# A change to a kernel

A Trainium2 kernel in raw Bass. Each change is traced through the code before it is run; then its result is given, and at the end why.

## The inputs

From the reference program:

~~~python
D_MODEL = 1024
BATCH = 1
SEQ = 512
DEPTH = 1
HEAD_DIM = 64
N_HEADS = 8
N_KV_HEADS = 2
GROUP = N_HEADS // N_KV_HEADS
WINDOW = 128
BLOCK = 128
ATTN_SCALE = HEAD_DIM ** -0.5
ATTN_WIDTH = N_HEADS * HEAD_DIM
KV_WIDTH = N_KV_HEADS * HEAD_DIM
CONV_GROUPS = 8
CONV_WIDTH = CONV_GROUPS * 64
CONV_K = 3
IN_WIDTH = ATTN_WIDTH + 2 * KV_WIDTH + 3 * CONV_WIDTH + 2 * D_MODEL
D_FF = 2816
FFN_CONV_K = 3
NORM_EPS = 1e-5
DEPTH_2 = 2
CHUNK = 64
MIX_WIDTH = D_MODEL
ATT_HEADS = 8
ATT_HEAD_DIM = 64
ATT_WIDTH = ATT_HEADS * ATT_HEAD_DIM
LEFT_CHUNKS = 8
BAND = (LEFT_CHUNKS + 1) * CHUNK
REL_CLIP = 256
RET_HEADS = 4
RET_HEAD_DIM = 128
RET_WIDTH = RET_HEADS * RET_HEAD_DIM
SPLIT_WIDTHS = (ATT_WIDTH, ATT_WIDTH, ATT_WIDTH, ATT_WIDTH,
                RET_WIDTH, RET_WIDTH, RET_WIDTH, RET_WIDTH)
IN_WIDTH_2 = sum(SPLIT_WIDTHS)
EPS = 1e-6
ROPE_BASE = 10000.0
NEG_INF = -1e30
_drawn_inputs = setup_inputs
def setup_inputs(seed=0):
    out = dict(first_inputs(seed))
    for name, value in second_inputs(seed + 1).items():
        if name != "x":
            out[name + "_2"] = value
    return out
def setup_inputs(seed=0):
    import zlib
    import numpy as np
    out = dict(_drawn_inputs(seed))
    spreads = {}
    factors = {'sinks': 7.599, 'ffn_norm': 2.922, 'rel_bias_2': 8.0, 'final_gain_2': 2.867}
    for name, (base, spread) in spreads.items():
        noise = np.random.default_rng([zlib.crc32(name.encode()), seed]).standard_normal(out[name].shape)
        drawn = base * np.exp(spread * noise) if base else spread * noise
        out[name] = __import__('jax').numpy.asarray(drawn.astype(out[name].dtype))
    for name, factor in factors.items():
        out[name] = (out[name] * factor).astype(out[name].dtype)
    return out
~~~

## The kernel

This version passes the check below. Parts that the changes do not touch are left out, as marked.

~~~python
from contextlib import ExitStack
import numpy as np
import concourse.bass as bass
from concourse import mybir
F32 = mybir.dt.float32
F32R = mybir.dt.float32r
I32 = mybir.dt.int32
ALU = mybir.AluOpType
ACT = mybir.ActivationFunctionType
P = 128
SEQ = 512
NB = SEQ // P
# ... lines 13 to 31 left out
def emptied(u):
    return u + 1 if u < DOWN else u - IN2 + DOWN + 8 + 1
# ... lines 34 to 58 left out
):
# ... lines 60 to 76 left out
    factor = keep("factor", [P, SEQ], F32)
# ... lines 78 to 140 left out
    cos_t = at("cos_t", [P, SEQ], F32, 92)
# ... lines 142 to 144 left out
    straight = at("straight", [P, SEQ], F32, 76)
    swapped = at("swapped", [P, SEQ], F32, 78)
# ... lines 147 to 173 left out
    unit_done = sem("unit_done")
    bank_empty = sem("bank_empty")
# ... lines 176 to 220 left out
    swap_ready = sem("swap_ready")
    straight_ready = sem("straight_ready")
# ... lines 223 to 257 left out
    def first_slot(u):
        return 2 * (u - 18)
# ... lines 260 to 297 left out
        for layer in range(LAYERS):
# ... lines 299 to 308 left out
    def _(pe):
# ... lines 310 to 318 left out
        def operands_wait(u):
            pe.wait_ge(lo_ready, u + 1)
            if u >= 4:
                pe.wait_ge(bank_empty, emptied(u - 4))
        def project(u, phase, order=tuple(range(KT)), middle=None, hi=x_hi, lo=x_lo, ready=x_ready,
# ... lines 324 to 335 left out
            done.then_inc(unit_done, 1)
# ... lines 337 to 408 left out
        def slot1(s):
            attention_slot(s, 0, blocks1, query1, key1, value1, soft1, turned1)
        for u in range(IN1, BRANCH):
# ... lines 412 to 416 left out
            project(u, 0, wait=u == 0, middle=(lambda u=u: slot1(first_slot(u))) if attends else None)
            if attends:
                slot1(first_slot(u) + 1)
# ... lines 420 to 426 left out
        for u in range(BRANCH, OUT1):
# ... lines 428 to 434 left out
            products(u, aux[u % 4][:], range(4, 8), [conv_hi[:, k, :] for k in range(4)],
                     [conv_lo[:, k, :] for k in range(4)], True, True).then_inc(unit_done, 1)
# ... lines 437 to 444 left out
        for u in range(DOWN, IN2):
            panel, c = divmod(u - DOWN, 2)
            pe.wait_ge(lo_ready, u + 1)
            for j in (2 * panel, 2 * panel + 1):
                half, k = j // 11, 2 * (j % 11)
                if half == 1 and k == 0 and c == 0:
                    pe.wait_ge(bank_empty, emptied(DOWN - 1))
# ... lines 452 to 457 left out
            done.then_inc(unit_done, 1)
# ... lines 459 to 462 left out
        for layer in range(LAYERS):
# ... lines 464 to 499 left out
            for i in range(32):
                u = u0 + i
                def slot(s, i=i, layer=layer):
                    if s % 2 == 0 and 9 <= s // 2 <= 12 or s % 2 == 0 and 21 <= s // 2 <= 24:
                        t = s // 2 - 9 if s // 2 <= 12 else s // 2 - 21 + 4
                        pe.wait_ge(bank_empty, emptied(u0 + s // 2 - 1))
                        if t == 4:
                            pe.wait_ge(mixed_read, 16 * (layer + 2))
                        if t != 0:
                            pe.wait_ge(v_ready, 1 + 8 * layer + t)
                        turn_v(v2_raw[:, (s // 2 - 1) % 2, :], t, aux[3])
                    if ATT2 <= s < ATT2 + 19:
                        if s == ATT2 + 3:
                            pe.wait_ge(v_ready, 1 + 8 * layer + 4)
                        slot2(s - ATT2)
                    if s >= 43:
                        if s == 49:
                            pe.wait_ge(v_ready, 1 + 8 * layer + 8)
                        ret_slot(s - 43)
                order = tuple(DOWN_ORDER) if layer == 0 else tuple(range(KT))
                project(u, 2 + layer, order=order, wait=i == 0, middle=lambda i=i: slot(2 * i))
                slot(2 * i + 1)
# ... lines 522 to 545 left out
    def _(act):
# ... lines 547 to 564 left out
        def split(u):
            if u >= UNITS:
                return
            n = u // 2
            act.wait_ge(raw_loaded[n % 2], 32 * (n // 2 + 1))
            if u >= 4:
                act.wait_ge(unit_done, u - 3)
            act.activation(w_hi[:, u % 4, :, :], raw[:, n % 2, :, (u % 2) * P:(u % 2 + 1) * P],
                           ACT.Copy).then_inc(hi_ready, 1)
        def input_tile(n, k, gain, two=False):
            act.activation(x_hi[:, k, :], h[:, k, :], ACT.Copy, scale=gain).then_inc(x_hi_ready, 1)
            square(n, k, two)
        def square(n, k, two=False):
            if n >= 1:
                act.wait_ge(sq_added, n)
            if two:
                act.activation(squares[:, 1, :], h[:, k, :], ACT.Square,
                               scale=cols[:, C_FIN + k:C_FIN + k + 1])
            act.activation(squares[:, 0, :], h[:, k, :], ACT.Square).then_inc(sq_ready, 1)
        def norm_root(index, norms):
            act.wait_ge(norm_inverted, index + 1)
            act.activation(r_tok[:, 0:norms, :], r_tok[:, 0:norms, :], ACT.Sqrt).then_inc(root_ready, 1)
        def spread(index, target):
            act.wait_ge(factor_spread, index + 1)
            act.activation(target[:], aux[3][:], ACT.Copy).then_inc(factor_ready, 1)
        def exps(i, n, soft, sink=None):
            for half in range(2):
                act.wait_ge(peak_ready, 2 * i + half + 1)
                negative = neg_peak[:, i % 2, half:half + 1]
                if sink is not None:
                    head = sink + half
                    act.activation(sink_exp[:, i % 2, half:half + 1], sink_cols[:, head:head + 1],
                                   ACT.Exp, bias=negative)
                block = soft(i, half, n * P)
                act.activation(block, block, ACT.Exp, bias=negative,
                               accum_out=total[:, i % 2, half:half + 1]).then_inc(exp_ready, 1)
        def copy_turned(i, half, n, turned):
            act.wait_ge(probs_turned, 2 * i + half + 1)
            if i >= 1:
                act.wait_ge(mixed, i)
            act.activation(turned[:, half, 0:n * P], aux[2][:, 0:n * P], ACT.Copy)\
                .then_inc(turned_ready, 1)
        def attention_slot(s, first, blocks, soft, turned, sink):
            if 2 <= s < 18:
                copy_turned(first + s - 2, 0, blocks(s - 2), turned)
            if s < 16:
                exps(first + s, blocks(s), soft, sink(s))
            if 2 <= s < 18:
                copy_turned(first + s - 2, 1, blocks(s - 2), turned)
        for u in range(4):
            split(u)
        act.wait_ge(cols_ready, 1)
        for k in range(KT):
            act.wait_ge(h_ready, k + 1)
            input_tile(k, k, cols[:, C_MIX + k:C_MIX + k + 1])
        norm_root(0, 1)
        spread(0, factor)
        blocks1 = lambda s: min(s % NB + 1, 2)
        def slot1(s):
            attention_slot(s, 0, blocks1, soft1, turned1, lambda s: 2 * (s // NB))
        def attn_round(t):
            act.wait_ge(mixed_read, 4 * t + 4)
            act.activation(attn_hi[:, t, :], q1[:, t, :], ACT.Copy).then_inc(attn_hi_ready, 1)
        for u in range(IN1, BRANCH):
# ... lines 629 to 634 stand in the diff
            if u < 6:
                act.wait_ge(bank_empty, u + 1)
                row = q1[:, u, :] if u < 4 else k_raw[:] if u == 4 else v_raw[:]
                if u == 4:
                    steps.then(act.activation(row, row, ACT.Identity, bias=bias))
                    steps.settle()
                    for g in range(2):
                        for half in range(2):
                            done = act.activation(k_twice[64 * half:64 * half + 64, g, :],
                                                  k_raw[64 * g:64 * g + 64, :], ACT.Copy)
                    done.then_inc(biased, 1)
                else:
                    act.activation(row, row, ACT.Identity, bias=bias).then_inc(biased, 1)
            if u == 7:
                act.wait_ge(v_turned, 1)
                turned_v = aux[3][:].rearrange("p (b g d) -> p b g d", b=NB, g=2)
                act.activation(v_twice[:, :, :, 0:64], turned_v, ACT.Copy)
                act.activation(v_twice[:, :, :, 64:128], turned_v, ACT.Copy).then_inc(v_ready, 1)
            if u in (10, 11, 16, 17):
                act.wait_ge(bank_empty, u + 1)
                act.activation(cx[:, u % 2, :], cx[:, u % 2, :], ACT.Identity, bias=bias)\
                    .then_inc(biased, 1)
            if u in (11, 12, 17, 18):
# ... lines 658 to 665 stand in the diff
            m = u - BRANCH
            for g in range(2):
                tile = 8 * g + m
                if g == 0 and u == BRANCH:
                    act.wait_ge(bank_empty, BRANCH)
                done = act.activation(gates[:, tile, :], gates[:, tile, :], ACT.Sigmoid,
                                      bias=cols[:, C_BIN + 18 + tile:C_BIN + 19 + tile])
            done.then_inc(gate_ready, 1)
            act.wait_ge(unit_done, u + 1)
            split(u + 4)
            act.wait_ge(merge_made, m + 1)
            act.activation(merged_hi[:, m, :], gates[:, m, :], ACT.Copy).then_inc(merged_hi_ready, 1)
        for u in range(OUT1, UP):
            m = u - OUT1
            act.wait_ge(unit_done, u + 1)
            split(u + 4)
            act.wait_ge(bank_empty, u + 1)
            input_tile(KT + m, m, cols[:, C_FFN + m:C_FFN + m + 1])
        norm_root(1, 1)
        def ff_tile(m):
            i, part = divmod(m, 4)
            tile = 2 * i + part % 2 + (FT if part >= 2 else 0)
            return i, part, tile, (gate_y if part < 2 else val_y)[:, part % 2, :]
        def start_tile(m):
            i, part, tile, target = ff_tile(m)
            act.wait_ge(bank_empty, UP + m + 1)
            if i:
                act.wait_ge(g_made if part < 2 else g_ready, 2 * i - 1 + part % 2)
            act.activation(target, up_in[:, m % 2, 2:SEQ + 2], ACT.Copy,
                           scale=taps[:, 88 + tile:89 + tile]).then_inc(conv_started, 1)
        def finish_tile(m):
            i, part, tile, target = ff_tile(m)
            if part < 2:
                act.wait_ge(up_made, m + 1)
                act.activation(target, target, ACT.Silu).then_inc(silu_ready, 1)
            else:
                k = 2 * i + part - 2
                act.wait_ge(g_made, k + 1)
                act.activation(g_hi[:, k, :], target, ACT.Copy).then_inc(g_hi_ready, 1)
        for u in range(UP, DOWN):
            act.wait_ge(unit_done, u + 1)
            split(u + 4)
            if u == UP:
                spread(1, factor)
            start_tile(u - UP)
            if u > UP:
                finish_tile(u - UP - 1)
        finish_tile(DOWN - UP - 1)
        act.wait_ge(g_ready, FT)
        act.dma_start(turns_i[:], positions_2.rearrange("(a s) -> a s", a=1).to_broadcast((P, SEQ)))\
            .then_inc(pos_loaded, 16)
        for u in range(DOWN, IN2):
            act.wait_ge(unit_done, u + 1)
            split(u + 4)
            if u == DOWN + 7:
                act.wait_ge(angle_ready, 2)
                act.activation(sin_t[:], sin_t[:], ACT.Sin).then_inc(rotary_ready, 1)
                act.activation(cos_t[:], cos_t[:], ACT.Sin).then_inc(rotary_ready, 1)
            panel, c = divmod(u - DOWN, 2)
            if panel in (5, 10):
                for ch in range(2):
                    n = (0 if panel == 5 else 4) + 2 * c + ch
                    k = DOWN_ORDER[n]
                    act.wait_ge(bank_empty, DOWN + n + 1)
                    input_tile(2 * KT + n, k, gg[:, k:k + 1], two=True)
        blocks2 = lambda s: s % NB + 1
        for layer in range(LAYERS):
            u0 = IN2 + LAYER_UNITS * layer
            def slot2(s, layer=layer):
                attention_slot(s, 16 + 16 * layer, blocks2, soft2, turned2, lambda s: None)
            def ret_norm(head, layer=layer):
                act.wait_ge(ret_read, 4 * layer + head + 1)
                act.activation(squares[:, head % 2, :], rq[:, head, :], ACT.Square)\
                    .then_inc(ret_squared, 1)
            def ret_root(head, layer=layer):
                act.wait_ge(ret_inverted, 4 * layer + head + 1)
                act.activation(r_tok[:, 0, :], r_tok[:, 0, :], ACT.Sqrt).then_inc(ret_root_ready, 1)
            def slot(s, layer=layer):
                if ATT2 <= s < ATT2 + 19:
                    slot2(s - ATT2)
                r = s - 43
                if 4 <= r <= 16 and r % 4 == 0:
                    ret_norm(r // 4 - 1)
                if r >= 7 and (r - 7) % 4 == 0:
                    ret_root((r - 7) // 4)
            act.wait_ge(unit_done, u0)
            if layer == 0:
                act.wait_ge(band_stored, 16)
            src = bass.AP(band_rows.tensor, 8 * layer * (BAND + 1), [[1, P], [BAND + 1, 8], [1, SEQ]])
            act.dma_start(rel[:], src).then_inc(rel_loaded, 16)
            if layer == 0:
                act.dma_start(decay[:].rearrange("p h s -> p (h s)"),
# ... lines 758 to 780 stand in the diff
                        act.wait_ge(rotated, 8 * layer + i - 12)
# ... lines 782 to 788 stand in the diff
                    act.activation(gate2[:, u % 4, :], gate2[:, u % 4, :], ACT.Silu)\
                        .then_inc(silu_ready, 1)
                if i >= 25:
                    t = i - 25
                    act.wait_ge(y_made, 8 * layer + t + 1)
                    act.activation(y_hi[:, t, :], gate2[:, (u - 1) % 4, :], ACT.Copy)\
                        .then_inc(y_hi_ready, 1)
            act.wait_ge(y_made, 8 * layer + 8)
            act.activation(y_hi[:, 7, :], gate2[:, (u0 + 31) % 4, :], ACT.Copy).then_inc(y_hi_ready, 1)
            for i in range(8):
                u = u0 + 32 + i
                act.wait_ge(unit_done, u + 1)
                split(u + 4)
                act.wait_ge(bank_empty, emptied(u))
                n = (3 + layer) * KT + i
                if layer < LAYERS - 1:
                    input_tile(n, i, cols[:, C_GAIN + KT + i:C_GAIN + KT + i + 1])
                else:
                    square(n, i)
                    if i >= 1:
                        act.wait_ge(out_turned, i)
                        act.activation(out_rows[:, :, (i - 1) * P:i * P],
                                       aux[(i - 1) % 2][:].rearrange("p (b d) -> p b d", b=NB), ACT.Copy)\
                            .then_inc(out_copied, 1)
        act.wait_ge(out_turned, KT)
        act.activation(out_rows[:, :, (KT - 1) * P:], aux[1][:].rearrange("p (b d) -> p b d", b=NB),
                       ACT.Copy).then_inc(out_copied, 1)
        norm_root(4, 1)
    @block.vector
    def _(dve):
        steps = Steps(dve, vector_step)
        def split(u):
            if u >= UNITS:
                return
            n = u // 2
            dve.wait_ge(hi_ready, u + 1)
            if u >= 4:
                dve.wait_ge(unit_done, u - 3)
            dve.tensor_tensor(w_lo[:, u % 4, :, :], raw[:, n % 2, :, (u % 2) * P:(u % 2 + 1) * P],
                              w_hi[:, u % 4, :, :].bitcast(F32), ALU.subtract).then_inc(lo_ready, 1)
        def input_rest(n, k, gain):
            dve.wait_ge(x_hi_ready, n + 1)
            dve.scalar_tensor_tensor(x_lo[:, k, :], h[:, k, :], gain, x_hi[:, k, :].bitcast(F32),
                                     ALU.mult, ALU.subtract).then_inc(x_ready, 1)
        def invert_norm(index, eps, two=False):
            dve.wait_ge(norm_summed, index + 1)
            steps.then(dve.tensor_scalar(r_tok[:, 0, :], aux[3][:, 0:NB], eps, None, ALU.add))
            steps.settle()
            if two:
                steps.then(dve.scalar_tensor_tensor(r_tok[:, 1, :], r_tok[:, 0, :], EPS2,
                                                    aux[3][:, NB:2 * NB], ALU.mult, ALU.add))
                steps.settle()
            norms = slice(0, 2 if two else 1)
            dve.reciprocal(r_tok[:, norms, :], r_tok[:, norms, :]).then_inc(norm_inverted, 1)
        def make_diagonal(which):
            for b in range(NB):
                done = dve.tensor_scalar(diagonal[:, b, :], ident[:], r_tok[:, which, b:b + 1], None,
                                         ALU.mult)
            done.then_inc(diagonal_ready, 1)
        def apply_factor(u, target, scale=None):
            if scale is None:
                dve.tensor_tensor(target, main[u % 4][:], factor[:], ALU.mult).then_inc(bank_empty, 1)
            else:
                dve.scalar_tensor_tensor(target, main[u % 4][:], scale, factor[:], ALU.mult, ALU.mult)\
                    .then_inc(bank_empty, 1)
        def soften(i, n, table, scale, start, soft):
# ... lines 855 to 861 left out
            for half in range(2):
                dve.wait_ge(peaked, 2 * i + half + 1)
                dve.tensor_scalar(neg_peak[:, i % 2, half:half + 1], peak[:, i % 2, half:half + 1],
                                  -1.0, None, ALU.mult).then_inc(peak_ready, 1)
# ... lines 866 to 872 left out
        def normalise(i, n, soft, with_sink):
# ... lines 874 to 881 left out
            for half in range(2):
                block = soft(i, half, n * P)
                dve.tensor_scalar(block, block, share[:, i % 2, half:half + 1], None, ALU.mult)\
                    .then_inc(probs_ready, 1)
        dve.wait_ge(vec_turned, 1)
        steps.then(dve.tensor_copy(cols[:], aux[0][:, 0:N_COLS]))
        steps.then(dve.tensor_copy(taps[:], aux[0][:, 128:260]))
        steps.settle()
        dve.tensor_tensor(gg[:], cols[:, C_FIN:C_FIN + KT], cols[:, C_GAIN:C_GAIN + KT], ALU.mult)\
            .then_inc(cols_ready, 1)
        for k in range(KT):
            dve.wait_ge(x_turned, k + 1)
            dve.tensor_copy(h[:, k, :], main[k % 4][:]).then_inc(h_ready, 1)
            if k < 4:
                split(k)
            if k >= 1:
                dve.wait_ge(h_ready, k)
                input_rest(k - 1, k - 1, cols[:, C_MIX + k - 1:C_MIX + k])
        dve.wait_ge(h_ready, KT)
        input_rest(KT - 1, KT - 1, cols[:, C_MIX + KT - 1:C_MIX + KT])
        dve.wait_ge(bias_loaded, 16)
        dve.tensor_copy(band[:, 0:383], bias_rows[:, 129:512])
        dve.tensor_copy(band[:, 383:BAND], bias_rows[:, 512:513].to_broadcast((16, 256)))
        dve.memset(band[:, BAND:BAND + 1], 0.0).then_inc(band_ready, 1)
        invert_norm(0, EPS1)
        dve.wait_ge(root_ready, 1)
        make_diagonal(0)
        def slot1(s):
            if s < 16:
                n = min(s % NB + 1, 2)
                table = window[:, 256 - n * P:256]
                soften(s, n, lambda half: table, 0.125,
                       lambda half: sink_cols[:, 2 * (s // NB) + half:2 * (s // NB) + half + 1], soft1)
            if 1 <= s < 17:
                normalise(s - 1, min((s - 1) % NB + 1, 2), soft1, True)
            if 3 <= s < 19:
                read_mixed(s - 3, (s - 3) // NB, (s - 3) % NB, q1)
        def attn_rest(t):
            dve.wait_ge(attn_hi_ready, t + 1)
            dve.tensor_tensor(attn_lo[:, t, :], q1[:, t, :], attn_hi[:, t, :].bitcast(F32),
                              ALU.subtract).then_inc(attn_ready, 1)
        def convolve(t, slot):
            bias_b = cols[:, C_BIN + 6 + t:C_BIN + 7 + t]
            bias_c = cols[:, C_BIN + 10 + t:C_BIN + 11 + t]
            tap = lambda j: cols[:, C_CONV + 4 * j + t:C_CONV + 4 * j + t + 1]
            dve.wait_ge(biased, 6 + t + 1)
            if t:
                dve.wait_ge(conv_hi_ready, t)
            else:
                dve.wait_ge(ident_ready, 2)
            steps.then(dve.scalar_tensor_tensor(conv_in[:, 2:], cc[:, slot, :], bias_c, cx[:, slot, :],
                                                ALU.add, ALU.mult))
            steps.settle()
            steps.then(dve.tensor_scalar(conv_f[:], conv_in[:, 2:], tap(2), None, ALU.mult))
            for j in (1, 0):
                steps.settle()
                steps.then(dve.scalar_tensor_tensor(conv_f[:], conv_in[:, j:SEQ + j], tap(j), conv_f[:],
                                                    ALU.mult, ALU.add))
            steps.settle()
            dve.scalar_tensor_tensor(conv_f[:], cb[:, slot, :], bias_b, conv_f[:], ALU.add, ALU.mult)\
                .then_inc(conv_made, 1)
            dve.wait_ge(conv_made, t + 1)
            dve.wait_ge(conv_hi_ready, t + 1)
            dve.tensor_tensor(conv_lo[:, t, :], conv_f[:], conv_hi[:, t, :].bitcast(F32),
                              ALU.subtract).then_inc(conv_ready, 1)
        dve.wait_ge(factor_ready, 1)
# ... lines 948 to 953 stand in the diff
                       cb[:, 0, :], cb[:, 1, :], cc[:, 0, :], cc[:, 1, :], cx[:, 0, :], cx[:, 1, :]]
            target = targets[u] if u < 12 else targets[u - 6] if u < 18 else gates[:, u - 18, :]
            apply_factor(u, target)
            if u in (11, 12, 17, 18):
# ... lines 958 to 965 stand in the diff
            m = u - BRANCH
            dve.wait_ge(unit_done, u + 1)
            split(u + 4)
            dve.wait_ge(gate_ready, m + 1)
            steps.then(dve.tensor_tensor(gates[:, m, :], main[u % 4][:], gates[:, m, :], ALU.mult))
            dve.tensor_tensor(gates[:, 8 + m, :], aux[u % 4][:], gates[:, 8 + m, :], ALU.mult)\
                .then_inc(bank_empty, 1)
            steps.settle()
            dve.wait_ge(bank_empty, u + 1)
            dve.tensor_tensor(gates[:, m, :], gates[:, m, :], gates[:, 8 + m, :], ALU.add)\
                .then_inc(merge_made, 1)
            dve.wait_ge(merge_made, m + 1)
            dve.wait_ge(merged_hi_ready, m + 1)
            dve.tensor_tensor(merged_lo[:, m, :], gates[:, m, :], merged_hi[:, m, :].bitcast(F32),
                              ALU.subtract).then_inc(merged_ready, 1)
        def add_residual(u, k, bank):
            dve.tensor_tensor(h[:, k, :], bank, h[:, k, :], ALU.add).then_inc(bank_empty, 1)
        for u in range(OUT1, UP):
            m = u - OUT1
            dve.wait_ge(unit_done, u + 1)
            split(u + 4)
            add_residual(u, m, main[u % 4][:])
            if m >= 1:
                input_rest(KT + m - 1, m - 1, cols[:, C_FFN + m - 1:C_FFN + m])
        dve.wait_ge(bank_empty, UP)
        input_rest(2 * KT - 1, KT - 1, cols[:, C_FFN + KT - 1:C_FFN + KT])
        invert_norm(1, EPS1)
        dve.wait_ge(root_ready, 2)
        make_diagonal(0)
        def ff_tile(m):
            i, part = divmod(m, 4)
            tile = 2 * i + part % 2 + (FT if part >= 2 else 0)
            return part, 2 * i + part - 2, tile, (gate_y if part < 2 else val_y)[:, part % 2, :]
        def convolve_ff(m):
            part, k, tile, target = ff_tile(m)
            dve.wait_ge(bank_empty, UP + m + 1)
            dve.wait_ge(conv_started, m + 1)
            steps.then(dve.scalar_tensor_tensor(target, up_in[:, m % 2, 1:SEQ + 1],
                                                taps[:, 44 + tile:45 + tile], target, ALU.mult, ALU.add))
            steps.settle()
            dve.scalar_tensor_tensor(target, up_in[:, m % 2, 0:SEQ], taps[:, tile:tile + 1], target,
                                     ALU.mult, ALU.add).then_inc(up_made, 1)
            if part >= 2:
                dve.wait_ge(up_made, m + 1)
                dve.wait_ge(silu_ready, k + 1)
                dve.tensor_tensor(target, target, gate_y[:, part % 2, :], ALU.mult).then_inc(g_made, 1)
        def gated_rest(m):
            part, k, tile, target = ff_tile(m)
            if part >= 2:
                dve.wait_ge(g_made, k + 1)
                dve.wait_ge(g_hi_ready, k + 1)
                dve.tensor_tensor(g_lo[:, k, :], target, g_hi[:, k, :].bitcast(F32), ALU.subtract)\
                    .then_inc(g_ready, 1)
        for u in range(UP, DOWN):
            m = u - UP
            dve.wait_ge(unit_done, u + 1)
            if m == 0:
                split(u + 4)
                dve.wait_ge(factor_ready, 2)
                dve.wait_ge(ident_ready, 3)
            if m >= 2:
                dve.wait_ge(up_made, m - 1)
            apply_factor(u, up_in[:, m % 2, 2:SEQ + 2])
            if m > 0:
                split(u + 4)
# ... lines 1031 to 1036 left out
        def take_turns(coarse):
            steps.settle()
            steps.then(dve.tensor_scalar(turns_f[:], angle[:], 1.0 / (2 * np.pi * coarse), None, ALU.mult))
# ... lines 1040 to 1043 left out
            for part in two_pi_parts(coarse):
                steps.settle()
                steps.then(dve.scalar_tensor_tensor(angle[:], turns_f[:], -part, angle[:],
                                                    ALU.mult, ALU.add))
        def rotary_step(step):
            if step == 0:
# ... lines 1050 to 1053 left out
                steps.then(dve.tensor_scalar(angle[:], angle[:], consts[:, 0:1], None, ALU.mult))
            elif step < 4:
                take_turns((2.0 ** 18, 2.0 ** 9, 1.0)[step - 1])
            else:
# ... lines 1058 to 1061 left out
                dve.tensor_scalar(sin_t[:], angle[:], consts[:, 1:2], None, ALU.mult)\
                    .then_inc(angle_ready, 1)
                steps.then(dve.tensor_scalar(turns_f[:], angle[:], -1.0, None, ALU.mult))
# ... lines 1065 to 1067 left out
                dve.tensor_scalar(cos_t[:], turns_f[:], -1.0, float(np.float32(np.pi / 2)),
                                  ALU.mult, ALU.add).then_inc(angle_ready, 1)
        for u in range(DOWN, IN2):
            dve.wait_ge(unit_done, u + 1)
            split(u + 4)
            panel, c = divmod(u - DOWN, 2)
            if DOWN + 2 <= u < DOWN + 7:
                rotary_step(u - DOWN - 2)
            if panel in (5, 10):
                for ch in range(2):
                    n = (0 if panel == 5 else 4) + 2 * c + ch
                    add_residual(u, DOWN_ORDER[n], (aux if panel == 5 else main)[2 * c + ch][:])
                for ch in range(2):
                    n = (0 if panel == 5 else 4) + 2 * c + ch
                    k = DOWN_ORDER[n]
                    dve.wait_ge(bank_empty, DOWN + n + 1)
                    input_rest(2 * KT + n, k, gg[:, k:k + 1])
        for layer in range(LAYERS):
            u0 = IN2 + LAYER_UNITS * layer
            def slot2(s, layer=layer):
                i = 16 + 16 * layer + s
                t, b = divmod(s, NB)
                if s < 16:
                    soften(i, b + 1, lambda half: rel[:, 2 * t + half, (b + 1) * P - 1::-1], 1.0,
                           lambda half: NO_MAX, soft2)
                if 1 <= s < 17:
                    normalise(i - 1, (s - 1) % NB + 1, soft2, False)
                if 3 <= s < 19:
                    read_mixed(i - 3, (s - 3) // NB, (s - 3) % NB, q2)
            def ret_slot(r, layer=layer):
                n = 16 * layer + r
                if r < 16:
                    head, j = divmod(r, NB)
                    dve.wait_ge(ret_scored, n + 1)
                    if r >= 2:
                        dve.wait_ge(ret_mixed, n - 1)
                    width = SEQ - j * P
                    dve.tensor_tensor(decayed[:, r % 2, 0:width], aux[r % 2][:, 0:width],
                                      decay[:, head, 0:width], ALU.mult).then_inc(ret_decayed, 1)
                if r >= 4 and r % 4 == 0 and r <= 16:
                    head = r // 4 - 1
                    dve.wait_ge(ret_mixed, 16 * layer + r)
                    dve.tensor_copy(rq[:, head, :], aux[2][:]).then_inc(ret_read, 1)
                if r >= 6 and (r - 6) % 4 == 0:
                    head = (r - 6) // 4
                    dve.wait_ge(ret_summed, 4 * layer + head + 1)
                    steps.then(dve.tensor_scalar(r_tok[:, 0, :], aux[3][:, 0:NB], 8.0, EPS2,
                                                 ALU.mult, ALU.add))
                    steps.settle()
                    dve.reciprocal(r_tok[:, 0, :], r_tok[:, 0, :]).then_inc(ret_inverted, 1)
                if r >= 7 and (r - 7) % 4 == 0:
                    head = (r - 7) // 4
                    dve.wait_ge(ret_root_ready, 4 * layer + head + 1)
                    for b in range(NB):
                        done = dve.tensor_scalar(diagonal[:, b, :], ident[:], r_tok[:, 0, b:b + 1], None,
                                                 ALU.mult)
                    done.then_inc(ret_diagonal, 1)
                if r >= 8 and (r - 8) % 4 == 0:
                    head = (r - 8) // 4
                    dve.wait_ge(ret_spread, 4 * layer + head + 1)
                    dve.tensor_tensor(rq[:, head, :], aux[3][:], rq[:, head, :], ALU.mult)\
                        .then_inc(ret_normed, 1)
            def slot(s):
                if ATT2 <= s < ATT2 + 19:
                    if s == ATT2:
                        dve.wait_ge(masked, layer + 1)
                    slot2(s - ATT2)
                if s >= 43:
# ... lines 1136 to 1141 stand in the diff
                if t >= 4:
                    dve.wait_ge(ret_normed, 4 * layer + t - 3)
                dve.tensor_tensor(gate2[:, u % 4, :], gate2[:, u % 4, :], source, ALU.mult)\
                    .then_inc(y_made, 1)
            def gate_rest(t, u, layer=layer):
                dve.wait_ge(y_hi_ready, 8 * layer + t + 1)
                dve.tensor_tensor(y_lo[:, t, :], gate2[:, u % 4, :], y_hi[:, t, :].bitcast(F32),
                                  ALU.subtract).then_inc(y_ready, 1)
# ... lines 1150 to 1155 stand in the diff
                    invert_norm(2 + layer, EPS2 if layer else EPS1, two=layer == 0)
                    dve.wait_ge(root_ready, 3 + layer)
                    make_diagonal(1 - layer)
                    dve.wait_ge(factor_ready, 3 + 2 * layer)
                    if layer == 0:
                        make_diagonal(0)
                        dve.wait_ge(factor_ready, 4)
                if i < 4:
                    apply_factor(u, q2[:, i, :], 0.125)
                elif i < 8:
                    apply_factor(u, k2[:, i - 4, :])
                elif i < 12 or 20 <= i < 24:
                    if i in (10, 11, 20, 21, 22, 23):
                        dve.wait_ge(v_turned, 1 + 8 * layer + (i - 9 if i < 12 else {20: 3, 21: 4}.get(i, i - 17)))
                    apply_factor(u, v2_raw[:, i % 2, :])
                elif i < 20:
                    n = 8 * layer + i - 12
                    if n == 0:
                        dve.wait_ge(rotary_ready, 2)
# ... lines 1175 to 1184 stand in the diff
                    apply_factor(u, gate2[:, u % 4, :])
                if layer == 0 and 2 <= i < 10:
                    k = i - 2
                    if k == 0:
# ... lines 1189 to 1195 stand in the diff
                    gate_rest(i - 26, u - 2)
            gate_tile(7, u0 + 31)
            gate_rest(6, u0 + 30)
            dve.wait_ge(y_made, 8 * layer + 8)
            gate_rest(7, u0 + 31)
            for i in range(8):
                u = u0 + 32 + i
                dve.wait_ge(unit_done, u + 1)
                split(u + 4)
                add_residual(u, i, main[u % 4][:])
                if layer < LAYERS - 1:
                    if i >= 1:
                        input_rest(3 * KT + i - 1, i - 1, cols[:, C_GAIN + KT + i - 1:C_GAIN + KT + i])
                else:
                    dve.wait_ge(bank_empty, emptied(u))
                    if i >= 2:
                        dve.wait_ge(out_turned, i - 1)
                    dve.tensor_scalar(scaled[:, i % 2, :], h[:, i, :], cols[:, C_FGAIN + i:C_FGAIN + i + 1],
                                      None, ALU.mult).then_inc(scaled_ready, 1)
            if layer < LAYERS - 1:
                dve.wait_ge(bank_empty, emptied(u0 + 39))
                input_rest(3 * KT + 7, 7, cols[:, C_GAIN + KT + 7:C_GAIN + KT + 8])
        invert_norm(4, EPS2)
        dve.wait_ge(root_ready, 5)
        dve.wait_ge(out_copied, KT)
        for b in range(NB):
            dve.tensor_scalar(out_rows[:, b, :], out_rows[:, b, :], r_tok[:, 0, b:b + 1], None, ALU.mult)\
                .then_inc(out_ready, 1)
    @block.gpsimd
    def _(pool):
        steps = Steps(pool, pool_step)
        steps.then(pool.memset(ident[:], 0.0))
        steps.then(pool.memset(mean[:], 1.0 / D))
        steps.then(pool.memset(ones[:], 1.0))
        steps.then(pool.memset(window[:], 0.0))
        steps.settle()
        pool.affine_select(out=ident[:], in_=ident[:], compare_op=ALU.not_equal, fill=1.0, base=0,
                           pattern=[[-1, P]], channel_multiplier=1).then_inc(ident_ready, 1)
        steps.then(pool.affine_select(out=window[:], in_=window[:], compare_op=ALU.is_gt, fill=MASKED,
                                      base=0, pattern=[[1, 256]], channel_multiplier=-1))
        steps.settle()
        steps.then(pool.affine_select(out=window[:], in_=window[:], compare_op=ALU.is_ge, fill=MASKED,
                                      base=P, pattern=[[-1, 256]], channel_multiplier=1))
        steps.settle()
        pool.memset(conv_in[:, 0:2], 0.0).then_inc(ident_ready, 1)
        def add_squares(n, which, first):
            target = sum_sq[:, which, :]
            if first:
                return pool.tensor_copy(target, squares[:, which, :])
            return pool.tensor_tensor(target, target, squares[:, which, :], ALU.add)
        def gather(n0, norms_read, two=False):
            for k in range(KT):
                pool.wait_ge(sq_ready, n0 + k + 1)
                if k == 0 and norms_read:
                    pool.wait_ge(norm_summed, norms_read)
                if two:
                    steps.then(add_squares(n0 + k, 1, k == 0))
                if k:
                    pool.wait_ge(sq_added, n0 + k)
                add_squares(n0 + k, 0, k == 0).then_inc(sq_added, 1)
                if two:
# ... lines 1257 to 1260 left out
        pool.wait_ge(unit_done, UP)
        pool.memset(up_in[:, :, 0:2], 0.0).then_inc(ident_ready, 1)
        gather(2 * KT, 2, two=True)
        for layer in range(LAYERS):
            pool.wait_ge(rel_loaded, 16 * (layer + 1))
            pool.memset(rel[0:64, :, 0:64], MASKED).then_inc(masked, 1)
            for n in range(8 * layer, 8 * layer + 8):
                pool.wait_ge(swap_ready, n + 1)
                if n == 0:
                    pool.wait_ge(rotary_ready, 2)
                steps.then(pool.tensor_tensor(swapped[:], swapped[:], sin_t[:], ALU.mult))
                steps.settle()
                pool.wait_ge(straight_ready, n + 1)
                target = (rq if n % 8 < 4 else rk)[:, n % 4, :]
                pool.tensor_tensor(target, straight[:], swapped[:], ALU.add).then_inc(rotated, 1)
# ... lines 1276 to 1299 left out
~~~

## The check

Each version is built for the chip and then run in the instruction-level simulator with its race detector on. The run must end, and the outputs must be finite and agree with the reference within bounds. A version can fail by a data race, a semaphore race, a deadlock, NaN or inf, wrong values, a read of memory that it has not written, or a refusal by the build. The simulator fills memory that was never written with NaN and refuses most reads of bytes that still belong to an earlier tile.

## Change 1, to the kernel above

~~~diff
--- before.py
+++ after.py
@@ -629,6 +629,7 @@
             tile = IN1_TILES[u]
             if 18 <= u < 28:
                 slot1(first_slot(u))
+                slot1(first_slot(u) + 1)
             act.wait_ge(unit_done, u + 1)
             split(u + 4)
             bias = cols[:, C_BIN + tile:C_BIN + tile + 1]
@@ -658,8 +659,6 @@
                 t = (11, 12, 17, 18).index(u)
                 act.wait_ge(conv_made, t + 1)
                 act.activation(conv_hi[:, t, :], conv_f[:], ACT.Copy).then_inc(conv_hi_ready, 1)
-            if 18 <= u < 28:
-                slot1(first_slot(u) + 1)
             if u in (21, 23, 25, 27):
                 attn_round((u - 21) // 2)
         for u in range(BRANCH, OUT1):
@@ -758,23 +757,21 @@
                               constants[:, 0:RET_HEADS * SEQ]).then_inc(decay_loaded, 16)
             for i in range(32):
                 u = u0 + i
-                slot(2 * i)
-                if i != 0:
-                    act.wait_ge(unit_done, u + 1)
-                    split(u + 4)
-                if i == 0:
-                    act.wait_ge(unit_done, u + 1)
-                    split(u + 4)
-                    norm_root(2 + layer, 2 - layer)
-                    spread(2 + 2 * layer, factor)
-                    if layer == 0:
-                        spread(3, swapped)
                 if 9 <= i <= 12 or 21 <= i <= 24:
                     t = i - 9 if i <= 12 else i - 21
                     act.wait_ge(v_turned, 1 + 8 * layer + (t if i <= 12 else 4 + t) + 1)
                     target = (v2 if i <= 12 else rv)[:, :, t * P:(t + 1) * P]
                     act.activation(target, aux[3][:].rearrange("p (b d) -> p b d", b=NB), ACT.Copy)\
                         .then_inc(v_ready, 1)
+                slot(2 * i)
+                slot(2 * i + 1)
+                act.wait_ge(unit_done, u + 1)
+                split(u + 4)
+                if i == 0:
+                    norm_root(2 + layer, 2 - layer)
+                    spread(2 + 2 * layer, factor)
+                    if layer == 0:
+                        spread(3, swapped)
                 if 12 <= i < 20:
                     act.wait_ge(bank_empty, emptied(u))
                     if layer or i > 12:
@@ -782,7 +779,6 @@
                     act.activation(swapped[0:64, :], straight[64:128, :], ACT.Copy)
                     act.activation(swapped[64:128, :], straight[0:64, :], ACT.Copy)\
                         .then_inc(swap_ready, 1)
-                slot(2 * i + 1)
                 if i >= 24:
                     n = 8 * layer + i - 24
                     act.wait_ge(bank_empty, emptied(u))
@@ -948,6 +944,7 @@
         for u in range(IN1, BRANCH):
             if 18 <= u < 28:
                 slot1(first_slot(u))
+                slot1(first_slot(u) + 1)
             dve.wait_ge(unit_done, u + 1)
             split(u + 4)
             targets = [q1[:, 0, :], q1[:, 1, :], q1[:, 2, :], q1[:, 3, :], k_raw[:], v_raw[:],
@@ -958,8 +955,6 @@
                 t = (11, 12, 17, 18).index(u)
                 dve.wait_ge(bank_empty, u)
                 convolve(t, t % 2)
-            if 18 <= u < 28:
-                slot1(first_slot(u) + 1)
             if u in (21, 23, 25, 27):
                 attn_rest((u - 21) // 2)
         for u in range(BRANCH, OUT1):
@@ -1136,6 +1131,10 @@
                     if s == 43 and layer == 0:
                         dve.wait_ge(decay_loaded, 16)
                     ret_slot(s - 43)
+            def rotate_straight(n):
+                dve.wait_ge(swap_ready, n + 1)
+                dve.tensor_tensor(straight[:], straight[:], cos_t[:], ALU.mult)\
+                    .then_inc(straight_ready, 1)
             def gate_tile(t, u, layer=layer):
                 dve.wait_ge(silu_ready, 2 * 11 + 8 * layer + t + 1)
                 source = q2[:, t, :] if t < 4 else rq[:, t - 4, :]
@@ -1150,6 +1149,9 @@
             for i in range(32):
                 u = u0 + i
                 slot(2 * i)
+                if 13 <= i < 21:
+                    rotate_straight(8 * layer + i - 13)
+                slot(2 * i + 1)
                 dve.wait_ge(unit_done, u + 1)
                 split(u + 4)
                 if i == 0:
@@ -1175,10 +1177,6 @@
                     if n:
                         dve.wait_ge(rotated, n)
                     apply_factor(u, straight[:])
-                    dve.wait_ge(bank_empty, emptied(u))
-                    dve.wait_ge(swap_ready, n + 1)
-                    dve.tensor_tensor(straight[:], straight[:], cos_t[:], ALU.mult)\
-                        .then_inc(straight_ready, 1)
                 else:
                     if i >= 28:
                         dve.wait_ge(y_ready, 8 * layer + i - 27)
@@ -1189,7 +1187,6 @@
                         dve.wait_ge(x_ready, 3 * KT)
                     dve.scalar_tensor_tensor(h[:, k, :], h[:, k, :], cols[:, C_FIN + k:C_FIN + k + 1],
                                              swapped[:], ALU.mult, ALU.mult)
-                slot(2 * i + 1)
                 if i >= 25:
                     gate_tile(i - 25, u - 1)
                 if i >= 26:
~~~

### Trace

1. Hunks in order.
 - ACT first layer: `slot1(first_slot(u) + 1)` moves from after the conv_hi copy to before `wait_ge(unit_done, u + 1)`, for u = 18..27. It touches soft1, turned1, aux[2], `peak_ready`, `exp_ready`, `probs_turned`, `mixed`.
 - ACT second part: the aux[3] copy into v2/rv moves before `slot(2 * i)`; `slot(2 * i + 1)` moves before `unit_done` and `split`; the i == 0 branch keeps its order.
 - DVE first layer: the same slot1 move, ahead of `split`, `apply_factor` and `convolve`.
 - DVE second part: new `rotate_straight(n)` on straight and cos_t, called at i = 13..20 between the two slots. The old multiply is removed with its waits on `bank_empty` (emptied(u)) and `swap_ready`. `slot(2 * i + 1)` moves before `unit_done`.

2. The PE order is unchanged: `project(u, ...)` calls slot 2i in its middle, signals `unit_done`, then runs `slot(2 * i + 1)`. Question: does DVE or ACT, now held in slot 2i+1 before `split(u + 4)`, starve project(u)? `operands_wait` needs lo_ready u+1 and `emptied(u - 4)`. Split(u) ran four iterations earlier, and bank u-4 was emptied by an earlier iteration. So the PE reaches slot 2i+1 without anything from iteration i of ACT or DVE beyond slot 2i. Project(u+1), which follows, has operands split at iteration i-3. No cycle arises here.

3. First layer by numbers. At u = 18, DVE issues slots 0 and 1, then waits for unit_done 19. The PE passes project(18), then slot 1. ACT's `exps` in slot 1 wait for peak_ready 3 and 4, made by DVE slot 1. DVE's `normalise(0)` needs exps of slot 0, earlier on ACT. At u = 22 (slots 8, 9), `copy_turned` handles blocks 6 and 7; block 7 waits for mixed 7, and its PE work sits in slots the PE reaches without DVE's unit 22. At u = 27, slots 18 and 19: `read_mixed(15)` is in slot 18. ACT's `attn_round(3)` waits for mixed_read 16 and still follows both slots.

4. Does convolution break? At u = 18, convolve(3) and its conv_hi copy now follow slot 1. Slot 1's printed waits name no conv semaphore. `convolve` keeps `bank_empty, u` = 18, biased 10 and conv_hi_ready 3, from earlier iterations. ACT waits for conv_made 4 after its own slots, and those slots need only DVE slots 0 and 1, ahead of convolve(3). The order is consistent on both queues.

5. ACT's moved v copy. At i = 9 it waits for v_turned 2 (layer 0). The PE makes that with `turn_v` at the head of slot 18, mid-project. The PE first waits `emptied(u0 + 8)`, which DVE posts in iteration 8. At i = 12, t = 3 is turned at the head of slot 24, after v_ready 4 from ACT's iteration 11; the copy posts v_ready 5 before ACT's slot 24. The PE's wait at `s == ATT2 + 3` is thus served no later in ACT's order than before. ATT2's value is in a line left out.

6. At i = 21, the PE's slot 42 waits `mixed_read, 16 * (layer + 2)` before turning t = 4. The copy now precedes ACT's slot 42. Could ACT's slot 42 be needed for that mixed_read? The last `copy_turned` is in attention slot 17, while `read_mixed(15)` is in DVE attention slot 18. The final attention slot has no ACT work, so only an earlier ACT slot could feed it. DVE's slots have become earlier relative to its unit wait, so the read is not delayed behind the PE's slot 42.
 At i = 24, the copy posts v_ready 1 + 8·layer + 8 before slots 48 and 49, and the PE asks for it at s == 49. The next PE write of aux[3] stays behind v_ready, so moving the ACT read before unit_done opens no bank conflict.

7. Rotation. The removed block carried two waits. Question: without `bank_empty, emptied(u)`, may DVE read straight before its own `apply_factor` has landed? Queue order on VectorE does not make a same-engine read-after-write safe, by the Trainium skill's VectorE page. The chain is: apply_factor posts bank_empty on completion; ACT runs `act.wait_ge(bank_empty, emptied(u))`, reads straight and posts swap_ready; `rotate_straight` waits `swap_ready, n + 1`. That wait carries the older one. It also covers ACT's read of straight before the in-place write, since the increment is on the second copy; the first copy reads `straight[64:128, :]`, and ACT is strict FIFO, so the second completes behind it, exactly as Pool's read of swapped already relies on.

8. Rotation by hand, layer 0. At i = 12, DVE writes straight; ACT swaps with no rotated wait and posts swap_ready 1. At i = 13, DVE runs slot 26, rotate(0), slot 27, then waits rotated 1 before overwriting straight. Pool needs swap_ready 1 and straight_ready 1, both issued by then. ACT's swap at i = 13 waits rotated 1, also available. At i = 16, rotate(3) needs swap_ready 4 from ACT's iteration 15. At i = 20, rotate(7) needs swap_ready 8 from ACT's iteration 19, where ACT waited rotated 7, fed by rotate(6) at DVE's i = 19. Rotated 8 precedes the first retention slot, s = 43 (i = 21).
 Layer 1: n = 8 at i = 12, rotated 8 already reached; rotate(8) at i = 13 follows the same pattern.

9. Can rotate and attention form a ring? At i = 13, DVE holds slot 27 behind swap_ready 1. ACT reaches that swap after slots 24 and 25 and unit_done. ACT's slot 25 needs DVE's slot 25, in DVE iteration 12. DVE's slot 26, before rotate(0), needs exps of the previous attention block, in ACT slot 25, also before the swap. ACT's slot 27 needs DVE's slot 27, after a swap ACT has already passed. Every edge goes backwards.

10. Retention slots. Slot 47 (i = 23): DVE copies aux[2] after ret_mixed and posts ret_read; ACT's `ret_norm` waits for it. The roots fall at r = 7, 11, 15, 19 (s = 50, 54, 58, 62), and DVE's spreads at s = 51, 55, 59, 63. DVE's slot 50 diagonal now sits just before slot 51, with `ret_spread` waiting between. ACT's slot 51 needs ret_read 2, posted in DVE's slot 51 before its spread wait. `gate_tile(4)` at i = 29 waits ret_normed 1, from slot 51. At i = 31, slot 63 gives ret_normed 4 before `gate_tile(7)`.

11. Operands and storage. `rotate_straight` uses the same [128, 512] F32 tiles and operation as before; no buffer is added. cos_t is first read by DVE at i = 13, after DVE waited `rotary_ready, 2` at n = 0. straight and cos_t live one iteration longer, to i = 20. Some placements at those offsets are in lines left out, but the printed y and gate work starts at i ≥ 24, after retention has consumed the rotated tiles. i == 0 has no slot work printed: slots 0 and 1 match neither range unless ATT2 were that small, which its v_ready wait contradicts.

12. Weighing. No step ended in a failure. The riskiest new access is `rotate_straight`'s in-place read and write of straight without its own bank_empty wait; `dve.wait_ge(swap_ready, n + 1)` closes it, through ACT's bank_empty wait. The other exposure is a ring through unprinted PE waits; the printed order gives none. The forecast is that the check should be passed.

Verdict before the run: it passes the check (chance of passing: 85 in 100).

### Result

The version passed the check.

## Why change 1 passed

A near version deadlocked:

~~~text
DeadlockException: Deadlock detected!
simulate(): machine quiescent with 5 timeline(s) still parked — deadlock:
  Core 0: PE waits for ACT, ACT waits for PE.
  Core 0: PE is stuck at I-4230 (EventSemaphore, just before kernel.py:363): v_ready (Sem133) is 4 and must be >= 5. ACT I-8145 (Activation, kernel.py:773) would add 1, but comes 8 instructions after I-8131, where ACT is stuck; 12 more instructions would add to it.
  Core 0: ACT is stuck at I-8131 (EventSemaphore, just before kernel.py:605): probs_turned (Sem142) is 34 and must be >= 35. PE I-4236 (Matmult, kernel.py:372) would add 1, but comes 5 instructions after I-4230, where PE is stuck; 61 more instructions would add to it.
[cut]
~~~

From that version to this one:

~~~diff
--- before.py
+++ after.py
@@ -758,4 +758,10 @@
             for i in range(32):
                 u = u0 + i
+                if 9 <= i <= 12 or 21 <= i <= 24:
+                    t = i - 9 if i <= 12 else i - 21
+                    act.wait_ge(v_turned, 1 + 8 * layer + (t if i <= 12 else 4 + t) + 1)
+                    target = (v2 if i <= 12 else rv)[:, :, t * P:(t + 1) * P]
+                    act.activation(target, aux[3][:].rearrange("p (b d) -> p b d", b=NB), ACT.Copy)\
+                        .then_inc(v_ready, 1)
                 slot(2 * i)
                 slot(2 * i + 1)
@@ -767,10 +773,4 @@
                     if layer == 0:
                         spread(3, swapped)
-                if 9 <= i <= 12 or 21 <= i <= 24:
-                    t = i - 9 if i <= 12 else i - 21
-                    act.wait_ge(v_turned, 1 + 8 * layer + (t if i <= 12 else 4 + t) + 1)
-                    target = (v2 if i <= 12 else rv)[:, :, t * P:(t + 1) * P]
-                    act.activation(target, aux[3][:].rearrange("p (b d) -> p b d", b=NB), ACT.Copy)\
-                        .then_inc(v_ready, 1)
                 if 12 <= i < 20:
                     act.wait_ge(bank_empty, emptied(u))
~~~

The easiest place to break is ACT's copy of `aux[3]` into `v2`. At i = 12 (layer 0) that copy raises `v_ready` from 4 to 5, and the PE waits for 5 at `if s == ATT2 + 3`. The change moves ACT's `slot(2 * i + 1)` earlier, so the copy had to move ahead of it.

In the near version the copy stood after both slots and `unit_done`. Its message has the PE needing `v_ready` 5 with 4 present, and ACT needing `probs_turned` 35 with 34. By `2 * i + half + 1`, 35 is block 17, half 0, which ACT copies in attention slot 3: the very slot where the PE waits. The PE's matmul I-4236 comes after its wait I-4230, and ACT's copy I-8145 comes after its wait I-8131. That is a ring.

Here the copy precedes both slots and waits only for `v_turned` 5, which the PE gives at the head of slot 24, needing `v_ready` 4. The older kernel had the copy between the slots and passed, so the blocked slot is likely 25 (`ATT2` 22; that line is left out). The deciding rule, in-order engines each waiting behind the other's later instruction, comes from code and message.

On a chip. No chip run of this version is shown, and a pass in the simulator leaves that open.

The trace in hindsight. The forecast was right. Step 5 decides it: the copy "posts v_ready 5 before ACT's slot 24", so the PE's wait at `s == ATT2 + 3` is served "no later in ACT's order than before". The near run fails at exactly that wait. One clause of step 11 is false, without harm to the verdict: at i = 24 retention has not yet consumed the rotated tiles, since DVE's `ret_slot` still waits for `ret_scored` up to r = 15, which is s = 58 (i = 29). Step 5 leaned on `ATT2`, which is left out, but its argument holds for any value. Step 12 ranked `rotate_straight` as the riskiest access and left the copy's place unnamed; its chain through `swap_ready` holds in the printed lines, and the passing run reports no race there. The result also settles, for the simulator, step 11's doubt about unprinted placements and step 12's about unprinted PE waits.

To carry over. When a change moves a slot with cross-engine waits earlier on one in-order engine, list the increments that it now overtakes, and check that the partner does not wait for one of them before feeding that slot.
